# A change to a kernel

A Trainium2 kernel in Tile. Each change is traced through the code before it is run; then its result is given, and at the end why.

## The inputs

From the reference program:

~~~python
D_MODEL = 1024
BATCH = 1
SEQ = 256
DEPTH = 1
MLSTM_HEADS = 4
MLSTM_HEAD_DIM = 256
MLSTM_WIDTH = MLSTM_HEADS * MLSTM_HEAD_DIM
MLSTM_CONV = 4
MLSTM_CHUNK = 64
MOBA_HEADS = 8
MOBA_HEAD_DIM = 128
MOBA_WIDTH = MOBA_HEADS * MOBA_HEAD_DIM
MOBA_BLOCK = 256
MOBA_TOPK = 3
MOBA_Q_CHUNK = 32
NUM_BUCKETS = 32
REL_MAX_DISTANCE = 128
D_FF = 2816
FFN_CONV = 3
ALPHA = (2 * DEPTH) ** 0.25
BETA = (8 * DEPTH) ** -0.25
LN_EPS = 1e-5
SPLIT_SIZES = (MLSTM_WIDTH, MLSTM_WIDTH, MLSTM_WIDTH, MLSTM_WIDTH,
               MLSTM_HEADS, MLSTM_HEADS,
               MOBA_WIDTH, MOBA_WIDTH, MOBA_WIDTH,
               D_MODEL, D_MODEL)
N_IN = 4 * MLSTM_WIDTH + 2 * MLSTM_HEADS + 3 * MOBA_WIDTH + 2 * D_MODEL
MLSTM_V_START = 2 * MLSTM_WIDTH
MLSTM_F_START = 4 * MLSTM_WIDTH + MLSTM_HEADS
MOBA_V_START = 4 * MLSTM_WIDTH + 2 * MLSTM_HEADS + 2 * MOBA_WIDTH
kernel_name = "hybrid_mlstm_moba_convffn_deepnorm"
~~~

The reference program's inputs, by name, type and shape:

~~~text
x: float32 [1, 256, 1024]
w_in: float32 [1, 1024, 9224]
b_in: float32 [1, 9224]
conv_qk: float32 [1, 4, 2048]
mlstm_norm: float32 [1, 1024]
rel_bias: float32 [32, 8]
w_branch_a: float32 [1, 1024, 1024]
w_branch_b: float32 [1, 1024, 1024]
w_out: float32 [1, 1024, 1024]
ln1_g: float32 [1, 1024]
ln1_b: float32 [1, 1024]
w_up: float32 [1, 1024, 5632]
conv_ffn: float32 [1, 3, 5632]
w_down: float32 [1, 2816, 1024]
ln2_g: float32 [1, 1024]
ln2_b: float32 [1, 1024]
~~~

## The kernel

This version passes the check below. Parts that the changes do not touch are left out, as marked.

~~~python
import math
from contextlib import ExitStack
import numpy as np
import concourse.bass as bass
import concourse.tile as tile
from concourse import mybir
from concourse._compat import with_exitstack
F32 = mybir.dt.float32
F32R = mybir.dt.float32r
BF16 = mybir.dt.bfloat16
AF = mybir.ActivationFunctionType
ALU = mybir.AluOpType
PSUM = bass.MemoryType.PSUM
DRAM = bass.MemoryType.DRAM
P = 128
S = 256
D = 1024
KT = D // P
NG = 4
D_FF = 2816
NF = D_FF // P
NB = 32
REL_MAX = 128
ALPHA = 2.0 ** 0.25
EPS = 1e-5
ATT_SCALE = 128.0 ** -0.5
NEG = -1.0e30
LTOE = 384
WCOLS = KT * 264
V_BQM, V_BKM, V_BQB, V_BKB, V_BVB, V_BGA, V_BGB = 0, 8, 16, 24, 32, 40, 48
V_CQK, V_NORM, V_LN1G, V_LN1B, V_CFF = 56, 120, 128, 136, 144
NV = V_CFF + 3 * 2 * NF
O_QM, O_KM, O_VM, O_O, O_I, O_F = 0, 1024, 2048, 3072, 4096, 4100
O_QB, O_KB, O_VB, O_GA, O_GB = 4104, 5128, 6152, 7176, 8200
# ... lines 35 to 47 left out
class Kernel:
    def __init__(self, ctx, tc, wst, wif, xt, x, vec, rows, bif, rel, ident, onehot, sel, out):
        self.ctx, self.tc, self.nc = ctx, tc, tc.nc
        self.wst, self.wif_d, self.xt_d, self.x_d, self.vec_d = wst, wif, xt, x, vec
        self.rows_d, self.bif_d, self.rel_d = rows, bif, rel
        self.ident_d, self.onehot_d, self.sel_d, self.out = ident, onehot, sel, out
        self.order = chunk_order()
        self.raw, self.w, self.extra = {}, {}, {}
    def load(self, s):
        if s >= len(self.order):
            return
        t = self.stream.tile([P, 2048], F32, tag="raw", name=f"raw{s}", bufs=3)
        n = 2 if s == 1 else 1
        w = 2048 // n
        for i in range(n):
            self.nc.sync.dma_start(t[:, i * w:(i + 1) * w], self.wst[s, :, i * w:(i + 1) * w])
        self.raw[s] = t
    def split_into(self, wh, wl, raw):
        self.nc.scalar.copy(wh, raw)
        self.nc.vector.tensor_sub(wl, raw, wh.bitcast(F32))
    def split(self, s):
        if s >= len(self.order) or s in self.w:
            return
        raw = self.raw.pop(s)
        if s in self.extra:
            wh, wl = self.extra.pop(s)
        else:
            wh = self.stream.tile([P, WCOLS], F32R, tag="wh", name=f"wh{s}", bufs=3)
            wl = self.stream.tile([P, WCOLS], F32R, tag="wl", name=f"wl{s}", bufs=3)
        if s == 3:
            vh, vl = (t.rearrange("p (k f) -> p k f", k=KT) for t in (wh, wl))
            vr = raw.rearrange("p (k f) -> p k f", k=KT)
            for i in range(2):
                k = slice(4 * i, 4 * i + 4)
                self.split_into(vh[:, k, 0:256], vl[:, k, 0:256], vr[:, k, :])
            self.split_into(vh[:, :, 256:264], vl[:, :, 256:264], self.wif)
        else:
            for i in range(2):
                c = slice(i * 1024, (i + 1) * 1024)
                self.split_into(wh[:, c], wl[:, c], raw[:, c])
            wh, wl = wh[:, 0:2048], wl[:, 0:2048]
        self.w[s] = (wh, wl)
    def mm3(self, ps, ah, al, bh, bl, start, stop):
        mm = self.nc.tensor.matmul
        mm(ps, ah, bh, start=start, stop=False)
        mm(ps, ah, bl, start=False, stop=False)
        mm(ps, al, bh, start=False, stop=stop)
    def mm_feat(self, s, ps, xh, xl):
        wh, wl = self.w.pop(s)
        wh = wh.rearrange("p (k f) -> p k f", k=KT)
        wl = wl.rearrange("p (k f) -> p k f", k=KT)
        for j in range(2):
            c = slice(j * P, (j + 1) * P)
            for k in range(KT):
                self.mm3(ps[:, j, :], wh[:, k, c], wl[:, k, c], xh[:, k, :], xl[:, k, :], k == 0, k == KT - 1)
    def mm_tok(self, w, ps, xh, xl, toks=(0, 1), kouter=False):
        wh, wl = w
        wh = wh.rearrange("p (k f) -> p k f", k=KT)
        wl = wl.rearrange("p (k f) -> p k f", k=KT)
        todo = [(k, t) for k in range(KT) for t in toks] if kouter else [(k, t) for t in toks for k in range(KT)]
        for k, t in todo:
            c = slice(t * P, (t + 1) * P)
            self.mm3(ps[t], xh[:, k, c], xl[:, k, c], wh[:, k, :], wl[:, k, :], k == 0, k == KT - 1)
    def ps_main(self, name):
        return self.psum.tile([P, 2, 256], F32, tag="mm", name=name, bufs=3)
    def ps_side(self, shape, name):
        return self.psum.tile(shape, F32, tag="sd", name=name, bufs=5)
    def run(self):
        tc, nc, ctx = self.tc, self.nc, self.ctx
        const = ctx.enter_context(tc.tile_pool(name="const", bufs=1))
        self.stream = ctx.enter_context(tc.tile_pool(name="stream", bufs=3))
        self.psum = ctx.enter_context(tc.tile_pool(name="psum", bufs=1, space=PSUM))
        dram = ctx.enter_context(tc.tile_pool(name="dram", bufs=1, space=DRAM))
        self.const = const
        ctx.enter_context(tc.manual_schedule())
        y_cm = tc.tile_pool(name="y", bufs=1, side="right")
        yp = y_cm.__enter__()
        mix_cm = tc.tile_pool(name="mix", bufs=1)
        mp = mix_cm.__enter__()
        self.yp, self.mp = yp, mp
        pre_cm = tc.tile_pool(name="pre", bufs=1)
        self.xp = xp = pre_cm.__enter__()
        warm = xp.tile([P, 512], BF16, name="warm")
# ... lines 131 to 134 left out
        xraw = xp.tile([P, KT, S], F32, tag="xraw", name="xraw")
        xth = mp.tile([P, KT, S], F32R, name="xth")
        xtl = mp.tile([P, KT, S], F32R, name="xtl")
        raw0 = self.stream.tile([P, 2048], F32, tag="raw", name="raw0", bufs=3)
        for i in range(4):
            nc.sync.dma_start(xraw[:, 2 * i:2 * i + 2], self.xt_d[:, 2 * i:2 * i + 2])
            nc.scalar.dma_start(raw0[:, i * 512:(i + 1) * 512], self.wst[0, :, i * 512:(i + 1) * 512])
        self.load(1)
        bo = xp.tile([P, D], F32, name="bo")
        self.bvm = mp.tile([P, D], F32, name="bvm")
        bif = xp.tile([P, 8], F32, name="bif")
        ident = const.tile([P, P], F32, name="ident")
        vec = const.tile([P, NV], F32, name="vec")
        sel = const.tile([4, 4, P], F32, name="sel")
        rel = xp.tile([NB, 8], F32, name="rel")
        onehot = xp.tile([NB, LTOE], F32, name="onehot")
        self.wif = xp.tile([P, KT, 8], F32, name="wif")
        dma = nc.sync.dma_start
        dma(bo, self.rows_d[0:1, :].to_broadcast([P, D]))
        self.load(2)
        dma(self.wif, self.wif_d)
        dma(rel, self.rel_d)
        dma(onehot, self.onehot_d)
        dma(vec, self.vec_d)
        dma(ident, self.ident_d)
        dma(bif, self.bif_d.to_broadcast([P, 8]))
        dma(sel, self.sel_d)
        self.ident, self.vec, self.sel = ident, vec, sel
        wh0 = self.stream.tile([P, WCOLS], F32R, tag="wh", name="wh0", bufs=3)[:, 0:2048]
        wl0 = self.stream.tile([P, WCOLS], F32R, tag="wl", name="wl0", bufs=3)[:, 0:2048]
# ... lines 165 to 177 left out
        sigo = mp.tile([P, 2, D], F32, name="sigo")
        self.sigo = sigo
        self.sg = {"ga": yp.tile([P, KT, S], F32, name="sga"), "gb": yp.tile([P, KT, S], F32, name="sgb")}
        self.yah = yp.tile([P, KT, S], F32R, name="yah")
        self.yal = yp.tile([P, KT, S], F32R, name="yal")
        self.ybh = yp.tile([P, KT, S], F32R, name="ybh")
        self.ybl = yp.tile([P, KT, S], F32R, name="ybl")
        self.hl = {n: (mp.tile([P, 2, S], F32R, name=n + "h"), mp.tile([P, 2, S], F32R, name=n + "l"))
                   for n in ("qm", "km", "qb", "kb", "vb")}
        self.vmh = mp.tile([P, 2, 258], F32R, name="vmh")
        self.vml = mp.tile([P, 2, 258], F32R, name="vml")
        g.memset(self.vmh[:, :, 256:258].bitcast(F32), 1.0)
        g.memset(self.vml[:, :, 256:258].bitcast(F32), 0.0)
        self.cbuf = mp.tile([P, 2, S + 3], F32, name="cbuf")
        g.memset(self.cbuf[:, :, 0:3], 0.0)
        self.cv = {n: mp.tile([P, 2, S], F32, name="cv" + n) for n in ("qm", "km")}
        self.ones4 = xp.tile([4, 2 * S], F32, name="ones4")
        g.memset(self.ones4[:, 0:S], 1.0)
        g.memset(self.ones4[:, S:2 * S], 0.0)
        self.mhalf = const.tile([P, 2], F32, name="mhalf")
        g.memset(self.mhalf, -0.5)
        N = len(self.order)
        self.evac = {}
        self.side_pe = {}
        self.side_elem = {}
# ... lines 203 to 211 left out
        scratch = dram.tile([8, P * LTOE], F32, name="scratch")
        self.scratch = scratch
        att_cm = tc.tile_pool(name="att", bufs=1)
        post_cm = tc.tile_pool(name="post", bufs=1)
        mg_cm = tc.tile_pool(name="merged", bufs=1)
        ffn_cm = tc.tile_pool(name="ffn", bufs=1)
        ahead_cm = tc.tile_pool(name="ahead", bufs=1, side="right")
        first = {k: self.order.index((k, 0)) for k in ("wa", "wo", "up")}
        for s, (kind, i) in enumerate(self.order):
            if s - 1 in self.evac:
                self.evac.pop(s - 1)()
            for f in self.side_elem.pop(s, []):
                f()
            if s == 7:
                pre_cm.__exit__(None, None, None)
                self.open_att(att_cm.__enter__())
            if s == first["wa"]:
                att_cm.__exit__(None, None, None)
                mix_cm.__exit__(None, None, None)
                self.open_post(post_cm.__enter__())
                mg = mg_cm.__enter__()
                self.mgh = mg.tile([P, KT, S], F32R, name="mgh")
                self.mgl = mg.tile([P, KT, S], F32R, name="mgl")
            if s == first["wo"]:
                y_cm.__exit__(None, None, None)
                zp = ahead_cm.__enter__()
                for j in range(2):
                    self.extra[first["up"] + j] = tuple(
                        zp.tile([P, 2048], F32R, name=f"ahead{n}{j}") for n in "hl")
            if s == first["up"]:
                mg_cm.__exit__(None, None, None)
                self.fp = ffn_cm.__enter__()
            self.split(s + 2)
            if s in (first["wo"], first["wo"] + 1):
                self.load(s + 5)
                self.split(s + 4)
            else:
                self.load(s + 5)
            getattr(self, "step_" + kind)(s, i, bo)
            for f in self.side_pe.pop(s, []):
                f()
        self.finish()
        ahead_cm.__exit__(None, None, None)
        ffn_cm.__exit__(None, None, None)
        post_cm.__exit__(None, None, None)
    def open_att(self, ap):
        g = self.nc.gpsimd
        self.ap = ap
        self.pt = [(ap.tile([P, 4, P], F32R, name=f"pth{i}"), ap.tile([P, 4, P], F32R, name=f"ptl{i}"))
                   for i in range(2)]
        for h, l in self.pt:
            g.memset(h[:, 0, :].bitcast(F32), 0.0)
            g.memset(l[:, 0, :].bitcast(F32), 0.0)
        self.load_band(0)
    def load_band(self, g):
        self.toe = self.ap.tile([P, 2, S], F32, tag="toe", name=f"toe{g}", bufs=1)
        src = self.scratch[2 * g:2 * g + 2, 127:127 + P * (LTOE - 1)].rearrange("h (p c) -> p h c", c=LTOE - 1)
        self.nc.gpsimd.dma_start(self.toe, src[:, :, 0:S])
    def step_o(self, s, c, bo):
        nc = self.nc
        ps = [self.ps_main(f"ps_o{c}"), self.ps_side([P, 2, 256], f"ps_o{c}b")]
        ps = [t.rearrange("p a b -> p (a b)") for t in ps]
        n = 264 if c == 3 else 256
        self.mm_tok(self.w.pop(s), [t[:, 0:n] for t in ps], self.xth, self.xtl, kouter=(c < 2))
        if c == 3:
            self.psg = ps
        def evac():
            so = self.sigo[:, :, c * 256:(c + 1) * 256]
            for t in range(2):
                nc.vector.tensor_add(so[:, t, :], ps[t][:, 0:256], bo[:, c * 256:(c + 1) * 256])
            nc.scalar.activation(so, so, AF.Sigmoid)
        self.evac[s] = evac
    def step_conv(self, s, n, g):
        nc = self.nc
        ps = self.ps_main(f"ps_{n}{g}")
        self.mm_feat(s, ps, self.xth, self.xtl)
        vb = (V_BQM if n == "qm" else V_BKM) + 2 * g
        ct = (0 if n == "qm" else 8) + 2 * g
        buf, cv = self.cbuf, self.cv[n]
        vec = self.vec
        def tap(t, j):
            c = V_CQK + t * 16 + ct + j
            return vec[:, c:c + 1]
        def evac():
            for j in range(2):
                nc.scalar.activation(buf[:, j, 3:], ps[:, j, :], AF.Identity, bias=vec[:, vb + j:vb + j + 1])
            for j in range(2):
                nc.vector.tensor_scalar(cv[:, j, :], buf[:, j, 3:], tap(3, j), None, op0=ALU.mult)
            for t in (2, 1, 0):
                for j in range(2):
                    nc.vector.scalar_tensor_tensor(cv[:, j, :], buf[:, j, t:t + S], tap(t, j), cv[:, j, :],
                                                   op0=ALU.mult, op1=ALU.add)
            if n == "km":
                for m in ("qm", "km"):
                    nc.scalar.activation(self.cv[m], self.cv[m], AF.Silu)
                for m in ("qm", "km"):
                    h, l = self.hl[m]
                    nc.scalar.copy(h, self.cv[m])
                    nc.vector.tensor_sub(l, self.cv[m], h.bitcast(F32))
        self.evac[s] = evac
    def step_qm(self, s, g, *a):
        self.step_conv(s, "qm", g)
    def step_km(self, s, g, *a):
        self.step_conv(s, "km", g)
    def step_feat(self, s, n, g, voff):
        nc = self.nc
        ps = self.ps_main(f"ps_{n}{g}")
        self.mm_feat(s, ps, self.xth, self.xtl)
        h, l = self.hl[n]
        def evac():
            for j in range(2):
                b = self.vec[:, voff + 2 * g + j:voff + 2 * g + j + 1]
                nc.scalar.activation(h[:, j, :], ps[:, j, :], AF.Identity, bias=b)
                nc.vector.scalar_tensor_tensor(l[:, j, :], ps[:, j, :], b, h[:, j, :].bitcast(F32),
                                               op0=ALU.add, op1=ALU.subtract)
        self.evac[s] = evac
    def step_qb(self, s, g, *a):
        self.step_feat(s, "qb", g, V_BQB)
    def step_kb(self, s, g, *a):
        self.step_feat(s, "kb", g, V_BKB)
    def step_vm(self, s, g, *a):
        nc = self.nc
        ps = self.ps_main(f"ps_vm{g}")
        self.mm_tok(self.w.pop(s), [ps[:, 0, :], ps[:, 1, :]], self.xth, self.xtl)
        def evac():
            row = self.bvm[:, g * 256:(g + 1) * 256].unsqueeze(1).to_broadcast([P, 2, 256])
            tmp = self.mp.tile([P, 2, 256], F32, tag="vtmp", name=f"vtmp{g}")
            nc.vector.tensor_add(tmp, ps, row)
            nc.scalar.copy(self.vmh[:, :, 0:256], tmp)
            nc.vector.tensor_sub(self.vml[:, :, 0:256], tmp, self.vmh[:, :, 0:256].bitcast(F32))
        self.evac[s] = evac
    def step_vb(self, s, g, *a):
        nc = self.nc
        ps = self.ps_main(f"ps_vb{g}")
        self.mm_tok(self.w.pop(s), [ps[:, 0, :], ps[:, 1, :]], self.xth, self.xtl)
        h, l = self.hl["vb"]
        def evac():
            nc.scalar.copy(h, ps)
            nc.vector.tensor_sub(l, ps, h.bitcast(F32))
        self.evac[s] = evac
    def step_gate(self, s, n, g, voff):
        nc = self.nc
        ps = self.ps_main(f"ps_{n}{g}")
        self.mm_feat(s, ps, self.xth, self.xtl)
        def evac():
            for j in range(2):
                b = self.vec[:, voff + 2 * g + j:voff + 2 * g + j + 1]
                nc.scalar.activation(self.sg[n][:, 2 * g + j, :], ps[:, j, :], AF.Identity, bias=b)
        self.evac[s] = evac
    def step_ga(self, s, g, *a):
        self.step_gate(s, "ga", g, V_BGA)
    def step_gb(self, s, g, *a):
        self.step_gate(s, "gb", g, V_BGB)
    def rel_bias_expand(self, rel, onehot):
        nc = self.nc
        st = {}
        def pe():
            ps = self.ps_side([8, LTOE], "ps_rel")
            nc.tensor.matmul(ps, rel, onehot, start=True, stop=True)
            st["ps"] = ps
        def elem():
            ev = self.xp.tile([8, LTOE], F32, name="ev")
            nc.vector.tensor_scalar(ev, st["ps"], 1.0 / ATT_SCALE, None, op0=ALU.mult)
            nc.vector.memset(ev[:, 256:LTOE], NEG)
            nc.gpsimd.dma_start(self.scratch.rearrange("h (p c) -> h p c", p=P),
                                ev.unsqueeze(1).to_broadcast([8, P, LTOE]))
        self.side_pe.setdefault(0, []).append(pe)
        self.side_elem.setdefault(1, []).append(elem)
    def gates_schedule(self, bif):
        nc, mp = self.nc, self.xp
        st = {}
        v = nc.vector
        def e0():
            gt = mp.tile([P, 2, 8], F32, name="gt")
            for t in range(2):
                v.tensor_add(gt[:, t, :], self.psg[t][:, 256:264], bif)
            st["gt"] = gt
        def p0():
            ps = self.ps_side([4, 2, S], "ps_gt")
            for w in range(2):
                for t in range(2):
                    nc.tensor.transpose(ps[:, w, t * P:(t + 1) * P], st["gt"][:, t, 4 * w:4 * w + 4], self.ident)
            st["ps"] = ps
        def e1():
            ps = st["ps"]
            big = mp.tile([P, KT, S], F32, tag="xraw", name="gates")
            fs, t1, F, G, M, nFM = (big[0:4, k, :] for k in range(6))
            nM = self.mp.tile([4, S], F32, name="g_nM")
            one, zero = self.ones4[:, 0:S], self.ones4[:, S:2 * S]
            v.tensor_copy(fs, ps[:, 1, :])
            v.scalar_tensor_tensor(t1, fs, -1.0, fs, op0=ALU.mult, op1=ALU.min)
            nc.scalar.activation(t1, t1, AF.Exp)
            nc.scalar.activation(t1, t1, AF.Ln, bias=1.0)
            v.scalar_tensor_tensor(fs, fs, 0.0, t1, op0=ALU.min, op1=ALU.subtract)
            v.tensor_tensor_scan(F, one, fs, 0.0, op0=ALU.mult, op1=ALU.add)
            v.tensor_sub(G, ps[:, 0, :], F)
            v.tensor_tensor_scan(M, zero, G, 0.0, op0=ALU.max, op1=ALU.max)
            v.tensor_scalar(nM, M, -1.0, None, op0=ALU.mult)
            v.scalar_tensor_tensor(nFM, F, -1.0, M, op0=ALU.mult, op1=ALU.subtract)
            st.update(G=G, nFM=nFM)
            self.nM = nM
        def p1():
            ps = self.ps_side([P, 2, 2, 4], "ps_gc")
            for w, n in enumerate(("G", "nFM")):
                for t in range(2):
                    nc.tensor.transpose(ps[:, w, t, :], st[n][:, t * P:(t + 1) * P], self.ident[0:4, 0:4])
            st["gc"] = ps
        def e2():
            self.gcol = self.const.tile([P, 2, 4], F32, name="gcol")
            self.floor = self.const.tile([P, 2, 4], F32, name="floor")
            v.tensor_copy(self.gcol, st["gc"][:, 0])
            nc.scalar.activation(self.floor, st["gc"][:, 1], AF.Exp)
        b = self.start_g[0]
        self.side_elem.setdefault(b, []).append(e0)
        self.side_pe.setdefault(b, []).append(p0)
        self.side_elem.setdefault(b + 1, []).append(e1)
        self.side_pe.setdefault(b + 2, []).append(p1)
        self.side_elem.setdefault(b + 3, []).append(e2)
    def group_schedule(self, g):
        nc = self.nc
        v, a = nc.vector, nc.scalar
        st = {}
        b = self.start_g[g]
        def pe_s():
            qh, ql = self.hl["qm"]
            kh, kl = self.hl["km"]
            psw = self.ps_side([P, S], f"psw{g}")
            nc.tensor.matmul(psw, self.sel[:, g, :], self.nM, start=True, stop=True)
            pss = self.ps_side([P, 2, S], f"pss{g}")
            for i, t in enumerate((1, 0)):
                c = slice(t * P, (t + 1) * P)
                for k in range(2):
                    self.mm3(pss[:, i, :], kh[:, k, c], kl[:, k, c], qh[:, k, :], ql[:, k, :], k == 0, k == 1)
            st["psw"], st["pss"] = psw, pss
        def el_s():
            wt = self.ap.tile([P, 3, P], F32, tag="wt", name=f"wt{g}")
# ... lines 448 to 452 left out
            sp = self.ap.tile([P, 3, P], F32, tag="sp", name=f"sp{g}")
            src = st["pss"].rearrange("p t c -> p (t c)")[:, P:]
            v.scalar_tensor_tensor(sp.rearrange("p t c -> p (t c)"), src, 1.0 / 16.0,
                                   wt.rearrange("p t c -> p (t c)"), op0=ALU.mult, op1=ALU.mult)
            sph = self.ap.tile([P, 3, P], F32R, tag="sph", name=f"sph{g}")
            spl = self.ap.tile([P, 3, P], F32R, tag="spl", name=f"spl{g}")
            a.copy(sph, sp)
            v.tensor_sub(spl, sp, sph.bitcast(F32))
            st["sp"] = (sph, spl)
        def pe_n():
            sph, spl = st["sp"]
            n0 = self.ps_side([P, 258], f"psn0_{g}")
            n1 = self.ps_side([P, 258], f"psn1_{g}")
            vh, vl = self.vmh, self.vml
            self.mm3(n0, sph[:, 1, :], spl[:, 1, :], vh[:, 0, :], vl[:, 0, :], True, True)
            self.mm3(n1, sph[:, 2, :], spl[:, 2, :], vh[:, 0, :], vl[:, 0, :], True, False)
            self.mm3(n1, sph[:, 0, :], spl[:, 0, :], vh[:, 1, :], vl[:, 1, :], False, True)
            st["n"] = (n0, n1)
        def el_n1():
            mv = self.ap.tile([P, 2, 2], F32, tag="mv", name=f"mv{g}")
            den = self.ap.tile([P, 2], F32, tag="den", name=f"den{g}")
            scl = self.ap.tile([P, 2], F32, tag="scl", name=f"scl{g}")
            yt = self.ap.tile([P, 2, S], F32, tag="yt", name=f"yt{g}")
            bs = self.ap.tile([P, 2, 6], F32, tag="bs", name=f"bs{g}")
            n = st["n"]
            T = range(2)
# ... lines 479 to 497 left out
        def el_n2():
            yt, scl = st["yt"], st["scl"]
            v.tensor_mul(scl, scl, st["den"])
            for t in range(2):
                a.activation(yt[:, t, :], yt[:, t, :], AF.Copy, scale=scl[:, t:t + 1])
        def pe_y():
            psy = self.ps_side([P, 2, S], f"psy{g}")
            for j in range(2):
                for t in range(2):
                    nc.tensor.transpose(psy[:, j, t * P:(t + 1) * P], st["yt"][:, t, j * P:(j + 1) * P], self.ident)
            st["psy"] = psy
        def el_y():
            for j in range(2):
                c = 2 * g + j
                gain = self.vec[:, V_NORM + c:V_NORM + c + 1]
                a.activation(self.yah[:, c, :], st["psy"][:, j, :], AF.Copy, scale=gain)
                v.scalar_tensor_tensor(self.yal[:, c, :], st["psy"][:, j, :], gain, self.yah[:, c, :].bitcast(F32),
                                       op0=ALU.mult, op1=ALU.subtract)
        def pe_l(i):
            qh, ql = self.hl["qb"]
            kh, kl = self.hl["kb"]
            ps = self.ps_side([P, 2, S], f"psl{g}_{i}")
            for t in range(2):
                c = slice(t * P, (t + 1) * P)
                self.mm3(ps[:, t, :], qh[:, i, c], ql[:, i, c], kh[:, i, :], kl[:, i, :], True, True)
            st["l", i] = ps
        def el_l(i):
            h = 2 * g + i
            ps = st["l", i]
            lg = self.ap.tile([P, 3, P], F32, tag="lg", name=f"lg{h}", bufs=2)
            mx = self.ap.tile([P, 2], F32, tag="mx", name=f"mx{h}", bufs=2)
            sm = self.ap.tile([P, 2], F32, tag="sm", name=f"sm{h}", bufs=2)
            seg = ((lg[:, 0, :], ps[:, 0, 0:P], self.toe[:, i, P:2 * P]),
                   (lg[:, 1:3, :].rearrange("p t c -> p (t c)"), ps[:, 1, :], self.toe[:, i, :]))
            for t, (o, p, tb) in enumerate(seg):
                v.tensor_tensor_reduce(out=o, in0=p, in1=tb, scale=ATT_SCALE, scalar=-3.0e38, op0=ALU.add, op1=ALU.max,
                                       accum_out=mx[:, t:t + 1])
            v.tensor_scalar(mx, mx, -1.0, None, op0=ALU.mult)
            for t, (o, p, tb) in enumerate(seg):
                a.activation(o, o, AF.Exp, bias=mx[:, t:t + 1], accum_out=sm[:, t:t + 1])
            st["p", i] = lg
            st["m", i] = seg, sm
        def el_l2(i):
            seg, sm = st["m", i]
            v.reciprocal(sm, sm)
            for t, (o, p, tb) in enumerate(seg):
                v.tensor_scalar(o, o, sm[:, t:t + 1], None, op0=ALU.mult)
        def pe_t(i):
            ps = self.ps_side([P, 3, P], f"pst{g}_{i}")
            for k in range(3):
                nc.tensor.transpose(ps[:, k, :], st["p", i][:, k, :], self.ident)
            st["t", i] = ps
        def el_t(i):
            th, tl = self.pt[i]
            ps = st["t", i]
            a.copy(th[:, 1:4, :], ps)
            v.tensor_sub(tl[:, 1:4, :], ps, th[:, 1:4, :].bitcast(F32))
        def pe_o():
            ps = self.ps_side([P, 2, S], f"pso{g}")
            vh, vl = self.hl["vb"]
            for i in range(2):
                th, tl = self.pt[i]
                c = slice(i * P, (i + 1) * P)
                self.mm3(ps[:, i, :], vh[:, 0, c], vl[:, 0, c], th[:, 1:3, :], tl[:, 1:3, :], True, False)
                self.mm3(ps[:, i, :], vh[:, 1, c], vl[:, 1, c], th[:, 0::3, :], tl[:, 0::3, :], False, True)
            st["o"] = ps
        def el_o():
            ps = st["o"]
            for i in range(2):
                h = 2 * g + i
                bias = self.vec[:, V_BVB + h:V_BVB + h + 1]
                a.activation(self.ybh[:, h, :], ps[:, i, :], AF.Identity, bias=bias)
                v.scalar_tensor_tensor(self.ybl[:, h, :], ps[:, i, :], bias, self.ybh[:, h, :].bitcast(F32),
                                       op0=ALU.add, op1=ALU.subtract)
        def at(where, k, f):
            where.setdefault(b + k, []).append(f)
        if g:
            at(self.side_elem, 1, lambda: self.load_band(g))
        at(self.side_pe, 4, pe_s)
        at(self.side_pe, 4, lambda: pe_l(0))
        at(self.side_elem, 5, lambda: el_l(0))
        at(self.side_elem, 5, el_s)
        at(self.side_elem, 5, lambda: el_l2(0))
        at(self.side_pe, 5, lambda: pe_l(1))
        at(self.side_pe, 5, pe_n)
        at(self.side_elem, 6, lambda: el_l(1))
        at(self.side_elem, 6, el_n1)
        at(self.side_elem, 6, lambda: el_l2(1))
        at(self.side_pe, 6, lambda: pe_t(0))
# ... lines 587 to 594 left out
    def open_post(self, pp):
        nc = self.nc
        self.pp = pp
        self.xtok = pp.tile([P, 2, D], F32, name="xtok")
        nc.gpsimd.dma_start(self.xtok, self.x_d.rearrange("(t p) d -> p t d", p=P))
        self.load_ln_rows(0)
        self.x1 = pp.tile([P, 2, D], F32, name="x1")
        self.x1h = pp.tile([P, KT, S], F32R, name="x1h")
        self.x1l = pp.tile([P, KT, S], F32R, name="x1l")
    def load_ln_rows(self, i):
        self.lnrow = []
        for j in range(2):
            t = self.pp.tile([P, D], F32, tag=f"lnrow{j}", name=f"lnrow{i}{j}")
            self.nc.gpsimd.dma_start(t, self.rows_d[2 + 2 * i + j:3 + 2 * i + j, :].to_broadcast([P, D]))
            self.lnrow.append(t)
    def step_wa(self, s, c, *a):
        nc = self.nc
        ps = self.ps_main(f"ps_wa{c}")
        self.mm_feat(s, ps, self.yah, self.yal)
        def evac():
            ga = self.sg["ga"][:, 2 * c:2 * c + 2, :]
            nc.scalar.activation(ga, ga, AF.Sigmoid)
            nc.vector.tensor_mul(ga, ps, ga)
        self.evac[s] = evac
    def step_wb(self, s, c, *a):
        nc = self.nc
        ps = self.ps_main(f"ps_wb{c}")
        self.mm_feat(s, ps, self.ybh, self.ybl)
        def evac():
            ga = self.sg["ga"][:, 2 * c:2 * c + 2, :]
            gb = self.sg["gb"][:, 2 * c:2 * c + 2, :]
            h, l = self.mgh[:, 2 * c:2 * c + 2, :], self.mgl[:, 2 * c:2 * c + 2, :]
            nc.scalar.activation(gb, gb, AF.Sigmoid)
            nc.vector.tensor_mul(gb, ps, gb)
            nc.vector.tensor_add(gb, gb, ga)
            nc.scalar.copy(h, gb)
            nc.vector.tensor_sub(l, gb, h.bitcast(F32))
        self.evac[s] = evac
    def step_wo(self, s, c, *a):
# ... lines 634 to 641 left out
        w0 = s - c
        def mm(t, cc):
            self.mm_tok(self.w[w0 + cc], [self.dst[0][cc], self.dst[1][cc]], self.mgh, self.mgl, toks=(t,))
        def pre(t, cols, bank):
            self.ln_part(self.st[t], self.xtok[:, t, :], self.acc[t][bank], cols)
        if c == 0:
            mm(0, 0)
            mm(1, 0)
            self.w.pop(s)
        elif c == 1:
            for cc in (1, 2, 3):
                mm(0, cc)
                if cc == 2:
                    pre(0, (0, 512), 0)
            def evac():
                pre(0, (512, 1024), 1)
                self.ln_scale(self.st[0])
                self.x1_tok(0)
            self.evac[s] = evac
        elif c == 2:
# ... lines 662 to 665 left out
            self.side_pe.setdefault(s, []).append(lambda: self.x1_transpose(0))
            def evac():
                self.x1_split(0)
                pre(1, (0, 512), 0)
                pre(1, (512, 768), 1)
            self.evac[s] = evac
        else:
            mm(1, 3)
            self.w.pop(w0 + 3)
            def evac():
                pre(1, (768, 1024), 2)
                self.ln_scale(self.st[1])
                self.x1_tok(1)
            self.evac[s] = evac
    def ln_tiles(self, name):
        pp = self.pp
        return {"r": pp.tile([P, D], F32, tag="lnr", name="r" + name, bufs=2),
                "bs": pp.tile([P, 3, 6], F32, tag="lnbs", name="bs" + name, bufs=2),
                "mv": pp.tile([P, 2], F32, tag="lnmv", name="mv" + name, bufs=2),
                "rs": pp.tile([P, 1], F32, tag="lnrs", name="rs" + name, bufs=2), "n": 0}
    def ln_part(self, st, res, acc, cols):
        v = self.nc.vector
        c = slice(*cols)
        v.scalar_tensor_tensor(st["r"][:, c], res[:, c], ALPHA, acc, op0=ALU.mult, op1=ALU.add)
        v.bn_stats(st["bs"][:, st["n"], :], st["r"][:, c])
        st["n"] += 1
    def ln_scale(self, st):
        nc, v = self.nc, self.nc.vector
        v.bn_aggr(st["mv"], st["bs"][:, 0:st["n"], :].rearrange("p a b -> p (a b)"))
        v.tensor_scalar(st["rs"], st["mv"][:, 1:2], EPS, None, op0=ALU.add)
        nc.gpsimd.tensor_tensor(st["rs"], st["rs"], self.mhalf[:, 0:1], op=ALU.pow)
    def ln_apply(self, out, st, cols):
        v = self.nc.vector
        for c in cols:
            v.scalar_tensor_tensor(st["r"][:, c], st["r"][:, c], st["mv"][:, 0:1], self.lnrow[0][:, c],
                                   op0=ALU.subtract, op1=ALU.mult)
        for c in cols:
            v.scalar_tensor_tensor(out[:, c], st["r"][:, c], st["rs"], self.lnrow[1][:, c],
                                   op0=ALU.mult, op1=ALU.add)
    def x1_tok(self, t):
        for h in range(2):
            self.ln_apply(self.x1[:, t, :], self.st[t], [slice(h * 512 + q * 256, h * 512 + q * 256 + 256)
                                                         for q in range(2)])
    def x1_transpose(self, t):
        nc = self.nc
        self.pst = []
        for h in range(2):
            ps = self.ps_main(f"ps_t{t}{h}").rearrange("p a b -> p (a b)")
            for k in range(4):
                kk = 4 * h + k
                nc.tensor.transpose(ps[:, k * P:(k + 1) * P], self.x1[:, t, kk * P:(kk + 1) * P], self.ident)
            self.pst.append(ps)
    def x1_split(self, t):
        tk = slice(t * P, (t + 1) * P)
        for h in range(2):
            k = slice(4 * h, 4 * h + 4)
            self.split_into(self.x1h[:, k, tk], self.x1l[:, k, tk], self.pst[h].rearrange("p (a b) -> p a b", a=4))
    def step_up(self, s, i, *a):
        if i == 0:
            self.hid = {}
            self.pt_up = [self.ps_main(f"ps_up{j}") for j in range(2)]
        if i < 2:
            for j in range(2):
                self.mm_tok(self.w[s - i + j], [self.pt_up[j][:, t, :] for t in range(2)], self.x1h, self.x1l,
                            toks=(i,))
            if i == 0:
                def trans():
                    self.x1_transpose(1)
                    self.x1_split(1)
                self.side_pe.setdefault(s, []).append(trans)
                return
            del self.w[s - 1], self.w[s]
            tu = self.fp.tile([P, 2, 2, S], F32, name="tu")
            def evac():
                for j in range(2):
                    self.nc.scalar.copy(tu[:, j], self.pt_up[j])
            def back():
                for j in range(2):
                    ps = self.ps_main(f"ps_upT{j}")
                    for f in range(2):
                        for t in range(2):
                            self.nc.tensor.transpose(ps[:, f, t * P:(t + 1) * P], tu[:, j, t, f * P:(f + 1) * P],
                                                     self.ident)
                    self.pt_up[j] = ps
            self.evac[s] = evac
            self.side_pe.setdefault(s + 1, []).append(back)
            for j in range(2):
                self.side_elem.setdefault(s + 2, []).append(lambda j=j: self.up_evac(j, self.pt_up[j]))
            return
        ps = self.ps_main(f"ps_up{i}")
        self.mm_feat(s, ps, self.x1h, self.x1l)
        if i == 2:
            self.side_elem.setdefault(s + 1, []).append(lambda: self.up_evac(i, ps))
        else:
            self.evac[s] = lambda: self.up_evac(i, ps)
    def up_evac(self, i, ps):
        v, act, pp = self.nc.vector, self.nc.scalar, self.fp
        def tap(t, j):
            c = V_CFF + t * 2 * NF + j * NF + i
            return self.vec[:, c:c + 1]
        cu = pp.tile([P, 2, S], F32, tag="cu", name=f"cu{i}", bufs=2)
        hh = pp.tile([P, S], F32R, tag="hh", name=f"hh{i}", bufs=6)
        hl = pp.tile([P, S], F32R, tag="hlo", name=f"hl{i}", bufs=6)
        for j in range(2):
            act.activation(cu[:, j, :], ps[:, j, :], AF.Copy, scale=tap(2, j))
        for t in (1, 0):
            o = 2 - t
            for j in range(2):
                v.scalar_tensor_tensor(cu[:, j, o:], ps[:, j, :S - o], tap(t, j), cu[:, j, o:],
                                       op0=ALU.mult, op1=ALU.add)
        act.activation(cu[:, 0, :], cu[:, 0, :], AF.Silu)
        v.tensor_mul(cu[:, 0, :], cu[:, 0, :], cu[:, 1, :])
        act.copy(hh, cu[:, 0, :])
        v.tensor_sub(hl, cu[:, 0, :], hh.bitcast(F32))
        self.hid[i] = (hh, hl)
        if i == 5:
            self.load_ln_rows(1)
    def step_dn(self, s, d, *a):
        if d == 0:
            self.st = [self.ln_tiles(f"2_{t}") for t in range(2)]
            a0 = [self.ps_side([P, 512], f"ffn0{h}") for h in range(2)]
            a1 = [self.ps_side([P, 512], "ffn10"), self.ps_side([P, 256], "ffn11"), self.ps_side([P, 256], "ffn12")]
            self.acc = [list(zip(a0, ((0, 512), (512, 1024)))),
                        list(zip(a1, ((0, 512), (512, 768), (768, 1024))))]
        def mm(dd, kk, t, ps, cols):
            w = [x.rearrange("p (k f) -> p k f", k=2)[:, kk, slice(*cols)] for x in self.w[s - d + dd]]
            k = 2 * dd + kk
            hh, hl = (x[:, t * P:(t + 1) * P] for x in self.hid[k])
            self.mm3(ps, hh, hl, w[0], w[1], k == 0, k == NF - 1)
        def part(t, q):
            ps, cols = self.acc[t][q]
            self.ln_part(self.st[t], self.x1[:, t, :], ps, cols)
        n = NF // 2
        if d < n - 2:
            for kk in range(2):
                for t in range(2):
                    for ps, cols in self.acc[t]:
                        mm(d, kk, t, ps, cols)
            self.w.pop(s)
            return
        t = d - (n - 2)
        for ps, cols in self.acc[t]:
            for dd in (n - 2, n - 1):
                for kk in range(2):
                    mm(dd, kk, t, ps, cols)
        if t == 0:
            def evac():
                part(0, 0)
                part(0, 1)
                self.ln_scale(self.st[0])
                self.ln2_out(0)
            self.evac[s] = evac
    def ln2_out(self, t):
        for h in range(2):
            cols = [slice(h * 512 + q * 256, h * 512 + q * 256 + 256) for q in range(2)]
            self.ln_apply(self.st[t]["r"], self.st[t], cols)
            c = slice(h * 512, (h + 1) * 512)
            self.nc.sync.dma_start(self.out[0, t * P:(t + 1) * P, c], self.st[t]["r"][:, c])
    def finish(self):
        for ps, cols in self.acc[1]:
            self.ln_part(self.st[1], self.x1[:, 1, :], ps, cols)
        self.ln_scale(self.st[1])
        self.ln2_out(1)
@with_exitstack
def tile_hybrid_layer(ctx, tc, *args):
    Kernel(ctx, tc, *args).run()
_INS = ["wst", "wif", "xt", "x", "vec", "rows", "bif", "rel", "ident", "onehot", "sel"]
def _buckets(n):
    half = NB // 2
    nf = np.maximum(n, half).astype(np.float32)
    large = half + (np.log(nf / np.float32(half)) / math.log(REL_MAX / half) * (NB - half)).astype(np.int32)
    return np.where(n < half, n, np.minimum(large, NB - 1))
def _layout(w_in, b_in, conv_qk, mlstm_norm, rel_bias, w_branch_a, w_branch_b, w_out, ln1_g, ln1_b, w_up, conv_ffn,
            w_down, ln2_g, ln2_b, x):
    def cols(w, off, n=256):
        return w[:, off:off + n].reshape(KT, P, n).transpose(1, 0, 2).reshape(P, KT * n)
    start = {"o": O_O, "qm": O_QM, "km": O_KM, "vm": O_VM, "qb": O_QB, "kb": O_KB, "vb": O_VB, "ga": O_GA, "gb": O_GB}
    flat = {"wa": w_branch_a, "wb": w_branch_b, "wo": w_out}
    order = chunk_order()
    wst = np.empty((len(order), P, 2048), np.float32)
    up = w_up.reshape(KT, P, 2, NF, P)
# ... lines 847 to 855 left out
    def col(a):
        return a.reshape(-1, P).T
    vec = np.concatenate(
        [col(b_in[o:o + D]) for o in (O_QM, O_KM, O_QB, O_KB, O_VB, O_GA, O_GB)]
        + [col(conv_qk), col(mlstm_norm), col(ln1_g), col(ln1_b), col(conv_ffn)], axis=1)
    rows = np.stack([b_in[O_O:O_O + D], b_in[O_VM:O_VM + D], ln1_g, ln1_b, ln2_g, ln2_b])
    dist = 255 - np.arange(LTOE)
    onehot = ((np.arange(NB)[:, None] == _buckets(np.maximum(dist, 0))[None, :]) & (dist >= 0)[None, :])
    sel = np.broadcast_to(np.eye(4, dtype=np.float32)[:, :, None], (4, 4, P))
# ... lines 865 to 877 left out
def kernel(**inputs):
# ... lines 879 to 885 left out
    for name in _INS:
        a = np.ascontiguousarray(lay[name])
        arrays[f"in_{name}_dram"] = a
        args.append(nc.dram_tensor(f"in_{name}_dram", a.shape, mybir.dt.from_np(a.dtype), kind="ExternalInput").ap())
    args.append(nc.dram_tensor("out_0_dram", (1, S, D), F32, kind="ExternalOutput").ap())
# ... lines 891 to 895 left out
~~~

## The check

Each version is built for the chip and then run in the instruction-level simulator with its race detector on. The run must end, and the outputs must be finite and agree with the reference within bounds. A version can fail by a data race, a semaphore race, a deadlock, NaN or inf, wrong values, a read of memory that it has not written, or a refusal by the build. The simulator fills memory that was never written with NaN and refuses most reads of bytes that still belong to an earlier tile. Tile gives a tile its slot at its first write; tiles of one tag take their slots in the order in which the code first writes them, while other ready work may be reordered; a deadlock over slots is found when the kernel is built.

## Change 1, to the kernel above

~~~diff
--- before.py
+++ after.py
@@ -66,8 +66,11 @@
         self.nc.scalar.copy(wh, raw)
         self.nc.vector.tensor_sub(wl, raw, wh.bitcast(F32))
     def split(self, s):
+        for f in self.split_parts(s):
+            f()
+    def split_parts(self, s):
         if s >= len(self.order) or s in self.w:
-            return
+            return []
         raw = self.raw.pop(s)
         if s in self.extra:
             wh, wl = self.extra.pop(s)
@@ -77,16 +80,13 @@
         if s == 3:
             vh, vl = (t.rearrange("p (k f) -> p k f", k=KT) for t in (wh, wl))
             vr = raw.rearrange("p (k f) -> p k f", k=KT)
-            for i in range(2):
-                k = slice(4 * i, 4 * i + 4)
-                self.split_into(vh[:, k, 0:256], vl[:, k, 0:256], vr[:, k, :])
-            self.split_into(vh[:, :, 256:264], vl[:, :, 256:264], self.wif)
+            cuts = [tuple(t[:, 4 * i:4 * i + 4, 0:256] for t in (vh, vl, vr)) for i in range(2)]
+            cuts.append((vh[:, :, 256:264], vl[:, :, 256:264], self.wif))
         else:
-            for i in range(2):
-                c = slice(i * 1024, (i + 1) * 1024)
-                self.split_into(wh[:, c], wl[:, c], raw[:, c])
             wh, wl = wh[:, 0:2048], wl[:, 0:2048]
+            cuts = [tuple(t[:, i * 1024:(i + 1) * 1024] for t in (wh, wl, raw)) for i in range(2)]
         self.w[s] = (wh, wl)
+        return [lambda c=c: self.split_into(*c) for c in cuts]
     def mm3(self, ps, ah, al, bh, bl, start, stop):
         mm = self.nc.tensor.matmul
         mm(ps, ah, bh, start=start, stop=False)
@@ -138,8 +138,7 @@
         raw0 = self.stream.tile([P, 2048], F32, tag="raw", name="raw0", bufs=3)
         for i in range(4):
             nc.sync.dma_start(xraw[:, 2 * i:2 * i + 2], self.xt_d[:, 2 * i:2 * i + 2])
-            nc.scalar.dma_start(raw0[:, i * 512:(i + 1) * 512], self.wst[0, :, i * 512:(i + 1) * 512])
-        self.load(1)
+            nc.sync.dma_start(raw0[:, i * 512:(i + 1) * 512], self.wst[0, :, i * 512:(i + 1) * 512])
         bo = xp.tile([P, D], F32, name="bo")
         self.bvm = mp.tile([P, D], F32, name="bvm")
         bif = xp.tile([P, 8], F32, name="bif")
@@ -150,15 +149,14 @@
         onehot = xp.tile([NB, LTOE], F32, name="onehot")
         self.wif = xp.tile([P, KT, 8], F32, name="wif")
         dma = nc.sync.dma_start
+        self.load(1)
+        self.load(2)
         dma(bo, self.rows_d[0:1, :].to_broadcast([P, D]))
-        self.load(2)
         dma(self.wif, self.wif_d)
-        dma(rel, self.rel_d)
-        dma(onehot, self.onehot_d)
-        dma(vec, self.vec_d)
-        dma(ident, self.ident_d)
         dma(bif, self.bif_d.to_broadcast([P, 8]))
-        dma(sel, self.sel_d)
+        for t, d in ((ident, self.ident_d), (vec, self.vec_d), (rel, self.rel_d), (onehot, self.onehot_d),
+                     (sel, self.sel_d)):
+            nc.gpsimd.dma_start(t, d)
         self.ident, self.vec, self.sel = ident, vec, sel
         wh0 = self.stream.tile([P, WCOLS], F32R, tag="wh", name="wh0", bufs=3)[:, 0:2048]
         wl0 = self.stream.tile([P, WCOLS], F32R, tag="wl", name="wl0", bufs=3)[:, 0:2048]
@@ -218,14 +216,11 @@
         ahead_cm = tc.tile_pool(name="ahead", bufs=1, side="right")
         first = {k: self.order.index((k, 0)) for k in ("wa", "wo", "up")}
         for s, (kind, i) in enumerate(self.order):
-            if s - 1 in self.evac:
-                self.evac.pop(s - 1)()
-            for f in self.side_elem.pop(s, []):
-                f()
             if s == 7:
                 pre_cm.__exit__(None, None, None)
                 self.open_att(att_cm.__enter__())
             if s == first["wa"]:
+                self.elem_work(s)
                 att_cm.__exit__(None, None, None)
                 mix_cm.__exit__(None, None, None)
                 self.open_post(post_cm.__enter__())
@@ -233,27 +228,41 @@
                 self.mgh = mg.tile([P, KT, S], F32R, name="mgh")
                 self.mgl = mg.tile([P, KT, S], F32R, name="mgl")
             if s == first["wo"]:
+                self.elem_work(s)
                 y_cm.__exit__(None, None, None)
                 zp = ahead_cm.__enter__()
                 for j in range(2):
                     self.extra[first["up"] + j] = tuple(
                         zp.tile([P, 2048], F32R, name=f"ahead{n}{j}") for n in "hl")
             if s == first["up"]:
+                self.elem_work(s)
                 mg_cm.__exit__(None, None, None)
                 self.fp = ffn_cm.__enter__()
-            self.split(s + 2)
+            late = s == first["up"]
+            self.elem_work(s, [] if late else self.split_parts(s + 2))
+            self.load(s + 5)
             if s in (first["wo"], first["wo"] + 1):
-                self.load(s + 5)
                 self.split(s + 4)
-            else:
-                self.load(s + 5)
             getattr(self, "step_" + kind)(s, i, bo)
             for f in self.side_pe.pop(s, []):
                 f()
+            if late:
+                self.split(s + 2)
         self.finish()
         ahead_cm.__exit__(None, None, None)
         ffn_cm.__exit__(None, None, None)
         post_cm.__exit__(None, None, None)
+    def elem_work(self, s, split=()):
+        work = self.evac.pop(s - 1, [])
+        work = (list(work) if isinstance(work, (list, tuple)) else [work]) + self.side_elem.pop(s, [])
+        split = list(split)
+        cut = (len(work) + 1) // 2
+        for i, f in enumerate(work):
+            f()
+            if i + 1 == cut and split:
+                split.pop(0)()
+        for f in split:
+            f()
     def open_att(self, ap):
         g = self.nc.gpsimd
         self.ap = ap
@@ -292,7 +301,7 @@
         def tap(t, j):
             c = V_CQK + t * 16 + ct + j
             return vec[:, c:c + 1]
-        def evac():
+        def taps():
             for j in range(2):
                 nc.scalar.activation(buf[:, j, 3:], ps[:, j, :], AF.Identity, bias=vec[:, vb + j:vb + j + 1])
             for j in range(2):
@@ -301,14 +310,12 @@
                 for j in range(2):
                     nc.vector.scalar_tensor_tensor(cv[:, j, :], buf[:, j, t:t + S], tap(t, j), cv[:, j, :],
                                                    op0=ALU.mult, op1=ALU.add)
-            if n == "km":
-                for m in ("qm", "km"):
-                    nc.scalar.activation(self.cv[m], self.cv[m], AF.Silu)
-                for m in ("qm", "km"):
-                    h, l = self.hl[m]
-                    nc.scalar.copy(h, self.cv[m])
-                    nc.vector.tensor_sub(l, self.cv[m], h.bitcast(F32))
-        self.evac[s] = evac
+        def act():
+            for m in ("qm", "km"):
+                nc.scalar.activation(self.cv[m], self.cv[m], AF.Silu)
+            for m in ("qm", "km"):
+                self.split_into(*self.hl[m], self.cv[m])
+        self.evac[s] = [taps, act] if n == "km" else [taps]
     def step_qm(self, s, g, *a):
         self.step_conv(s, "qm", g)
     def step_km(self, s, g, *a):
@@ -375,8 +382,8 @@
             nc.vector.memset(ev[:, 256:LTOE], NEG)
             nc.gpsimd.dma_start(self.scratch.rearrange("h (p c) -> h p c", p=P),
                                 ev.unsqueeze(1).to_broadcast([8, P, LTOE]))
-        self.side_pe.setdefault(0, []).append(pe)
-        self.side_elem.setdefault(1, []).append(elem)
+        self.side_pe.setdefault(3, []).append(pe)
+        self.side_elem.setdefault(4, []).append(elem)
     def gates_schedule(self, bif):
         nc, mp = self.nc, self.xp
         st = {}
@@ -454,6 +461,9 @@
             src = st["pss"].rearrange("p t c -> p (t c)")[:, P:]
             v.scalar_tensor_tensor(sp.rearrange("p t c -> p (t c)"), src, 1.0 / 16.0,
                                    wt.rearrange("p t c -> p (t c)"), op0=ALU.mult, op1=ALU.mult)
+            st["spf"] = sp
+        def el_s2():
+            sp = st["spf"]
             sph = self.ap.tile([P, 3, P], F32R, tag="sph", name=f"sph{g}")
             spl = self.ap.tile([P, 3, P], F32R, tag="spl", name=f"spl{g}")
             a.copy(sph, sp)
@@ -577,6 +587,7 @@
         at(self.side_pe, 4, lambda: pe_l(0))
         at(self.side_elem, 5, lambda: el_l(0))
         at(self.side_elem, 5, el_s)
+        at(self.side_elem, 5, el_s2)
         at(self.side_elem, 5, lambda: el_l2(0))
         at(self.side_pe, 5, lambda: pe_l(1))
         at(self.side_pe, 5, pe_n)
@@ -645,9 +656,7 @@
         def pre(t, cols, bank):
             self.ln_part(self.st[t], self.xtok[:, t, :], self.acc[t][bank], cols)
         if c == 0:
-            mm(0, 0)
-            mm(1, 0)
-            self.w.pop(s)
+            self.mm_tok(self.w.pop(s), [self.dst[0][0], self.dst[1][0]], self.mgh, self.mgl, kouter=True)
         elif c == 1:
             for cc in (1, 2, 3):
                 mm(0, cc)
@@ -723,7 +732,7 @@
     def step_up(self, s, i, *a):
         if i == 0:
             self.hid = {}
-            self.pt_up = [self.ps_main(f"ps_up{j}") for j in range(2)]
+            self.pt_up = [self.ps_side([P, 2, S], f"ps_up{j}") for j in range(2)]
         if i < 2:
             for j in range(2):
                 self.mm_tok(self.w[s - i + j], [self.pt_up[j][:, t, :] for t in range(2)], self.x1h, self.x1l,
@@ -749,37 +758,42 @@
                     self.pt_up[j] = ps
             self.evac[s] = evac
             self.side_pe.setdefault(s + 1, []).append(back)
-            for j in range(2):
-                self.side_elem.setdefault(s + 2, []).append(lambda j=j: self.up_evac(j, self.pt_up[j]))
+            self.up_parts = [self.up_evac(j, lambda j=j: self.pt_up[j]) for j in range(2)]
             return
         ps = self.ps_main(f"ps_up{i}")
         self.mm_feat(s, ps, self.x1h, self.x1l)
+        parts = self.up_evac(i, lambda: ps)
         if i == 2:
-            self.side_elem.setdefault(s + 1, []).append(lambda: self.up_evac(i, ps))
-        else:
-            self.evac[s] = lambda: self.up_evac(i, ps)
-    def up_evac(self, i, ps):
+            (a0, b0), (a1, b1) = self.up_parts
+            parts = [a0, a1, b0, parts[0], b1, parts[1]]
+        self.evac[s] = parts
+    def up_evac(self, i, get_ps):
         v, act, pp = self.nc.vector, self.nc.scalar, self.fp
+        st = {}
         def tap(t, j):
             c = V_CFF + t * 2 * NF + j * NF + i
             return self.vec[:, c:c + 1]
-        cu = pp.tile([P, 2, S], F32, tag="cu", name=f"cu{i}", bufs=2)
-        hh = pp.tile([P, S], F32R, tag="hh", name=f"hh{i}", bufs=6)
-        hl = pp.tile([P, S], F32R, tag="hlo", name=f"hl{i}", bufs=6)
-        for j in range(2):
-            act.activation(cu[:, j, :], ps[:, j, :], AF.Copy, scale=tap(2, j))
-        for t in (1, 0):
-            o = 2 - t
+        def conv():
+            ps = get_ps()
+            cu = st["cu"] = pp.tile([P, 2, S], F32, tag="cu", name=f"cu{i}", bufs=3)
             for j in range(2):
-                v.scalar_tensor_tensor(cu[:, j, o:], ps[:, j, :S - o], tap(t, j), cu[:, j, o:],
-                                       op0=ALU.mult, op1=ALU.add)
-        act.activation(cu[:, 0, :], cu[:, 0, :], AF.Silu)
-        v.tensor_mul(cu[:, 0, :], cu[:, 0, :], cu[:, 1, :])
-        act.copy(hh, cu[:, 0, :])
-        v.tensor_sub(hl, cu[:, 0, :], hh.bitcast(F32))
-        self.hid[i] = (hh, hl)
-        if i == 5:
-            self.load_ln_rows(1)
+                act.activation(cu[:, j, :], ps[:, j, :], AF.Copy, scale=tap(2, j))
+            for t in (1, 0):
+                o = 2 - t
+                for j in range(2):
+                    v.scalar_tensor_tensor(cu[:, j, o:], ps[:, j, :S - o], tap(t, j), cu[:, j, o:],
+                                           op0=ALU.mult, op1=ALU.add)
+            act.activation(cu[:, 0, :], cu[:, 0, :], AF.Silu)
+        def gate():
+            cu = st["cu"]
+            hh = pp.tile([P, S], F32R, tag="hh", name=f"hh{i}", bufs=6)
+            hl = pp.tile([P, S], F32R, tag="hlo", name=f"hl{i}", bufs=6)
+            v.tensor_mul(cu[:, 0, :], cu[:, 0, :], cu[:, 1, :])
+            self.split_into(hh, hl, cu[:, 0, :])
+            self.hid[i] = (hh, hl)
+            if i == 5:
+                self.load_ln_rows(1)
+        return [conv, gate]
     def step_dn(self, s, d, *a):
         if d == 0:
             self.st = [self.ln_tiles(f"2_{t}") for t in range(2)]
@@ -804,10 +818,10 @@
             self.w.pop(s)
             return
         t = d - (n - 2)
-        for ps, cols in self.acc[t]:
-            for dd in (n - 2, n - 1):
-                for kk in range(2):
-                    mm(dd, kk, t, ps, cols)
+        ks = [(dd, kk) for dd in (n - 2, n - 1) for kk in range(2)]
+        banks = self.acc[t]
+        for k, q in [(k, q) for k in ks for q in banks] if t == 0 else [(k, q) for q in banks for k in ks]:
+            mm(*k, t, *q)
         if t == 0:
             def evac():
                 part(0, 0)
~~~

### Trace

1. Hunks in order.
- `split` becomes `split_parts`, which returns closures; tags "wh", "wl", "raw"; for `s == 3` the cuts slice `vh`, `vl`, `vr` alike with `0:256`.
- `raw0` loads move from the scalar queue to the sync queue; `load(1)` moves later.
- `ident`, `vec`, `rel`, `onehot`, `sel` load from the gpsimd queue; `bo` loads after `load(2)`.
- Main loop: evac and side_elem work moves into `elem_work`. At `s == 7` it now follows `pre_cm.__exit__`. At "wa", "wo", "up" it precedes the pool exits. At `first["up"]`, `split(s + 2)` is late.
- `step_conv`: evac becomes `[taps, act]`.
- `rel_bias_expand`: steps 0/1 become 3/4 (`ps_rel` on tag "sd", `ev` in pool "pre", `scratch`).
- `el_s` is cut into `el_s` and `el_s2`.
- `step_wo` c=0: one `mm_tok` with `kouter=True` on `dst[0][0]`, `dst[1][0]`.
- `pt_up` moves from tag "mm" (3 slots) to "sd" (5 slots).
- `up_evac` becomes `[conv, gate]`; "cu" bufs 2 to 3.
- `step_dn`: for t=0 the last matmuls run k outermost.

2. Split cuts. For `s == 3`, `vr` is [P, 8, 256], so `0:256` is the full width; `vh`, `vl` are [P, 8, 264]. For the others, `wh[:, 0:2048]` is cut at 0:1024 and 1024:2048. Closures bind `c=c`. All parts are issued inside `elem_work` of step s, two steps before use, so `self.w[s + 2]` being set early reads nothing unwritten.

3. Tag "raw", 3 slots. Before: `split(s+2)` then `load(s+5)`. After: `elem_work` issues every remaining part (`for f in split: f()`) and then `load(s + 5)`, which takes the slot of raw s+2. At the "wo" steps, with W = first["wo"] and U = first["up"] = W+4 by the four c values:
- s=W: split W+2, load W+5 (slot of W+2), split W+4.
- s=W+1: split W+3, load W+6 (slot W+4), split W+5.
- s=W+2: `split_parts(W+4)` returns `[]`; load W+7 takes the slot of W+3, already split.
- s=W+3: load W+8 takes the slot of W+5, already split.

At s=U, `load(U+5)` precedes the late `split(U+2)`, and raw U+2, U+3, U+4 hold all three slots. Does that deadlock? `self.raw` keys differ, so the trace finds raw U+2. The load waits on the sync queue for the release of raw U+2, whose readers are `nc.scalar.copy` and `nc.vector.tensor_sub`. Those need raw U+2 (loaded at W+1) and a "wh"/"wl" slot from W, W+2 or so, whose PE readers come earlier. Between the load and the split lie `step_up` matmuls and `trans`, which need nothing from the sync queue. Writer order raw U+4, raw U+5 is kept. The run-time wait graph has no cycle. One risk remains: under `tc.manual_schedule()` the tile raw U+5 is first written in trace order before the readers that free its slot are traced. The Trainium skill does not say how the builder treats that; the printed lines show only a wait that can be met.

4. Step 7. Does elementwise work now use pool "pre" after it closes? `self.xp` users: `bo` in evac of "o" steps; `ev` at step 4; `gt` and `bif` in `e0` at b; `big` in `e1` at b+1; `p1` reads `G`, `nFM` at side_pe b+2; `e2` at b+3 uses only `const` and PSUM. `e0` reads `self.psg`, set at chunk 3 (the `s == 3` split with `wif`), so b ≥ 4. With b=4: e1 at 5, p1 at 6, e2 at 7. `p1` reads `big` from "pre" in side_pe, which in the old loop came after the exit at s=7, so b+2 ≤ 6 and b=4 if that read is to precede the exit. Step 7's elem work is then `e2` plus evac 6, a group-0 step, touching `mp`, `const`, PSUM. `start_g` and `chunk_order` are left out. `wif` is read by split 3 at s=1. `ones4` is read in e1 at 5. Nothing from "pre" is touched at 7.

5. Rel bias. `pe` at side_pe 3 reads `rel`, `onehot`; `elem` at 4 writes `ev` and DMAs to `scratch`; `load_band(0)` reads `scratch` at 7, a tracked DRAM tile, later in trace order. "sd" tiles: `ps_o0b` to `ps_o3b`, `ps_rel`, `ps_gt`, `ps_gc`. At step 4 the live ones are `ps_o3b` (until evac 3 and e0), `ps_rel`; then `ps_gt`. Under 5.

6. DMA moves. Plain fp32 to fp32 copies are legal from gpsimd. The first readers of `ident`, `vec`, `sel` are tile readers with tracked dependencies. Lines 165–177 and 203–211 are left out.

7. Pool exits. At "wa", `elem_work(s)` runs before `att_cm.__exit__`; the second call finds `evac.pop(s - 1, [])` and `side_elem.pop(s, [])` empty and only splits. Same at "wo" (evac of last "wb" reads `sg` before `y_cm` exits) and "up".

8. `step_conv`. `act` uses `split_into(h, l, cv)`: `copy(h, cv)`, `tensor_sub(l, cv, h.bitcast(F32))`, the removed lines exactly. `el_s2` follows `el_s` in the list, and `st["spf"]` is set before it is read; `pe_n` at side_pe 5 comes after both.

9. `step_wo` c=0 interleaves two accumulation groups, each beginning with `start=True`. The Trainium skill, "PSUM — Partial Sum Buffer", states that a second first-matmul in the same bank × quadrant clears the first group's bits. Do `dst[0][0]` and `dst[1][0]` share a bank? Their definition (634–641) is left out. The printed `pre` uses `self.acc[t][bank]`, per-token tiles with banks (0,512),(512,1024) for t=0 and three for t=1, five "sd" tiles; each PSUM tile is padded to a bank. On the printed lines the two tokens accumulate in different banks.

10. `pt_up` on "sd". The five `acc` tiles fill the tag in "wo". Token 0's two are last read by `pre(0, ...)` in c=1 and its evac; token 1's by evac c=2 and evac c=3, the latter issued in `elem_work(U)` before `step_up`. `ps_up0/1` get slots. Each holds tokens 0 and 1 in one bank: token 0's group is complete (k=0..7, stop) before token 1's start; data stays, only bits clear. They are read by evac at U+2, long before `step_dn` takes five "sd" tiles.

11. Tag "mm", 3 slots. U: `ps_t10`, `ps_t11`, read by `x1_split(1)`. U+2: `ps_up2`, then `back` writes `ps_upT0`, `ps_upT1`: three live. U+3 elem work: a0, a1, b0, conv2, b1, gate2 release all three before `ps_up3`. `get_ps` is evaluated at U+3, after `back` replaced `pt_up[j]`, so it yields the transposed tiles. `up_parts` is set at i=1, read at i=2.

12. Tag "cu": cu0, cu1, cu2 written in order with 3 slots. Growth is 2×256×4 = 2 KiB per partition; the total cannot be formed. "hh"/"hlo": written in order 0, 1, 2, gate i issued at the same step as the old evac, so `hid[k]` exists when `step_dn` reads it. The split cut at U+3 is (6+1)//2 = 3; split work touches none of these tiles.

13. `step_dn` t=0: `banks` are `ffn00`, `ffn01`, separate tiles; k runs 18..21 per bank, `start` only at k=0, `stop` at k=21. Order inside each bank is unchanged; `mm(*k, t, *q)` matches `(dd, kk, t, ps, cols)`.

14. Weighing. No fault follows from the printed lines. The riskiest new access is `load(U+5)` ahead of the late `split(U+2)` with all three "raw" slots held, closed by `if late: self.split(s + 2)` depending on nothing behind the load. Next come the interleaved `step_wo` groups and 2 KiB more SBUF. The forecast is a pass, a slot deadlock at build being the likeliest failure otherwise.

Verdict before the run: it passes the check (chance of passing: 62 in 100).

### Result

The version passed the check.

## Why change 1 passed

A near version read memory that it had not written, or went out of bounds:

~~~text
RuntimeError: Attempt to read data for sbuf tensor wh1_142 (id: 25) accessed memory that's uninitialized
~~~

From that version to this one:

~~~diff
--- before.py
+++ after.py
@@ -81,9 +81,9 @@
             vh, vl = (t.rearrange("p (k f) -> p k f", k=KT) for t in (wh, wl))
             vr = raw.rearrange("p (k f) -> p k f", k=KT)
-            cuts = [(t[:, 4 * i:4 * i + 4, 0:256] for t in (vh, vl, vr)) for i in range(2)]
+            cuts = [tuple(t[:, 4 * i:4 * i + 4, 0:256] for t in (vh, vl, vr)) for i in range(2)]
             cuts.append((vh[:, :, 256:264], vl[:, :, 256:264], self.wif))
         else:
             wh, wl = wh[:, 0:2048], wl[:, 0:2048]
-            cuts = [(t[:, i * 1024:(i + 1) * 1024] for t in (wh, wl, raw)) for i in range(2)]
+            cuts = [tuple(t[:, i * 1024:(i + 1) * 1024] for t in (wh, wl, raw)) for i in range(2)]
         self.w[s] = (wh, wl)
         return [lambda c=c: self.split_into(*c) for c in cuts]
~~~

The change most easily breaks in `split_parts`, which now builds slices first and runs them later through `lambda c=c: self.split_into(*c)`. The rule comes from the code, as plain Python scoping: a generator expression inside a list comprehension looks up `i` when it is consumed, not when it is created.

`tuple(t[:, i * 1024:(i + 1) * 1024] for t in (wh, wl, raw))` consumes each generator at once. Cut 0 then covers columns 0:1024 and cut 1 covers 1024:2048. For `s == 3`, `tuple(...)` likewise fixes k-slices 0:4 and 4:8.

The near version lacked `tuple`. Both generators were first consumed at `*c`, after the comprehension had ended with `i` equal to 1. Both calls wrote columns 1024:2048, and columns 0:1024 of `wh` and `wl` were never written.

The message reports an uninitialized read of `wh1_142`, the high half of chunk 1. It does not name the reader. The reader is likely the first matmul of `step_o` for that chunk, where `mm_tok` reads `wh[:, k, :]` at k = 0, columns 0:256, inside the unwritten half. `wh0` is allocated apart in `run`, which fits chunk 1 being the first hit.

On a chip those matmuls would likely take stale SBUF bytes as weights (not run).

The trace in hindsight. Step 2 decided it: it gave the cuts "0:1024 and 1024:2048", but credited only `c=c` and did not name `tuple(...)`, the call that binds `i`.

Step 2 is also false where it says all parts are issued inside `elem_work`, two steps before use. The late `split(s + 2)` and `split(s + 4)` run outside `elem_work`, and `step_wo` at c = 1 reads chunk W+3 in the step that splits it; each split is still traced before its reader.

Step 3 is loose on the late split's slot. It says the late split needs a slot "from W, W+2 or so". The "wh" tiles run W+1, W+2, W+3, then U+2, since U and U+1 come from `self.extra`; with 3 slots U+2 follows W+1.

Steps 4 and 9 rested on left-out lines (`start_g`, `chunk_order`, `self.dst`). The pass settles the build's handling of `load(s + 5)` before the late split, the banks of `dst`, and the 2 KiB of extra SBUF.

To carry over. When a change turns immediate work into closures that run later, check that every loop index is bound when the closure is built. A default argument such as `c=c` binds a generator expression, not the index inside it; `tuple(...)` does.
